# A change to a kernel

A Trainium2 kernel in raw Bass. Each change is traced through the code before it is run; then its result is given, and at the end why.

## The inputs

From the reference program:

~~~python
D_MODEL = 1024
BATCH = 1
SEQ = 256
DEPTH = 1
N_HEADS = 8
QK_NOPE_DIM = 64
QK_ROPE_DIM = 32
V_HEAD_DIM = 64
Q_LORA_RANK = 256
KV_LORA_RANK = 256
ROPE_THETA = 10000.0
ATTN_WIDTH = N_HEADS * V_HEAD_DIM
Q_BLOCK = 128
FOURIER_GROUPS = 8
FOURIER_GROUP_DIM = 64
FOURIER_WIDTH = FOURIER_GROUPS * FOURIER_GROUP_DIM
N_BRANCHES = 2
N_EXPERT_GROUPS = 4
EXPERTS_PER_GROUP = 8
N_EXPERTS = N_EXPERT_GROUPS * EXPERTS_PER_GROUP
TOP_K_INNER = 2
D_EXPERT = 256
N_ADA = 6
EPS = 1e-6
IN_SIZES = (Q_LORA_RANK, KV_LORA_RANK, QK_ROPE_DIM, FOURIER_WIDTH, N_BRANCHES * D_MODEL)
IN_SPLITS = tuple(int(v) for v in np.cumsum(IN_SIZES)[:-1])
IN_COLS = int(sum(IN_SIZES))
DEPTH_2 = 2
GRID_W = 64
CTX_LEN = 256
HEAD_DIM = 64
NA_HEADS = D_MODEL // 2 // HEAD_DIM
NA_WIN_ROWS = 8
NA_WIN_COLS = 16
DIFF_HEAD_DIM = 64
DIFF_V_DIM = 2 * DIFF_HEAD_DIM
DIFF_HEADS = D_MODEL // 2 // DIFF_V_DIM
NA_WIDTH = NA_HEADS * HEAD_DIM
DIFF_QK_WIDTH = DIFF_HEADS * 2 * DIFF_HEAD_DIM
N_MOD = 9
def setup_inputs(seed=0):
    out = dict(first_inputs(seed))
    for name, value in second_inputs(seed + 1).items():
        if name != "x":
            out[name + "_2"] = value
    return out
def setup_inputs(seed=0):
    import zlib
    import numpy as np
    out = dict(_drawn_inputs(seed))
    spreads = {}
    factors = {'g_norm_mix': 8.0,
     'g_q_lat': 8.0,
     'g_kv_lat': 8.0,
     'b_gates': 8.0,
     'g_norm_ffn': 2.821,
     'b_router_group': 6.133,
     'b_router_expert': 8.0,
     'na_rpb_2': 6.134}
    for name, (base, spread) in spreads.items():
        noise = np.random.default_rng([zlib.crc32(name.encode()), seed]).standard_normal(out[name].shape)
        drawn = base * np.exp(spread * noise) if base else spread * noise
        out[name] = __import__('jax').numpy.asarray(drawn.astype(out[name].dtype))
    for name, factor in factors.items():
        out[name] = (out[name] * factor).astype(out[name].dtype)
    return out
~~~

## The kernel

This version passes the check below. Parts that the changes do not touch are left out, as marked.

~~~python
import concourse.bass as bass
from concourse import mybir
from contextlib import ExitStack
import numpy as np
P = 128
D = 1024
KD = D // P
S = 256
TB = S // P
EPS = 1e-6
H1, NOPE, ROPE, VD = 8, 64, 32, 64
QKD = NOPE + ROPE
# ... lines 13 to 15 left out
NEXP = NG * NE8
FU = 256
D_FF = 2816
FF_UNITS = D_FF // FU
NA_H, DF_H, HD = 8, 4, 64
NKT = 2 * TB
GRID = 64
LAM_INIT = 0.2
NEG = -1e30
PAGE = 2048
SLOTS = 3
UNIT_PAGES = 3
MSLOTS = 2
ADA, FIN, MOD0, MOD1 = 0, 48, 64, 136
NMOD = 208
_o = 0
VCOL = {}
for _n, _w in (("g_mix", 8), ("g_ffn", 8), ("g_fin1", 8), ("norm_g", 48), ("g_fin2", 8), ("b_gates", 16),
               ("conv_w", 24), ("g_q", 2), ("g_kv", 2), ("c", 24), ("subln", 1)):
    VCOL[_n] = _o
    _o += _w
NVEC = _o
# ... lines 38 to 44 left out
    _n += _c
# ... lines 46 to 57 stand in the diff
    ctx = ExitStack()
    with ctx:
        def sb(name, shape, dt=f32):
            return ctx.enter_context(nc.sbuf_tensor(name, shape, dt))
        sems = {}
        def sem(name):
            if name not in sems:
                sems[name] = ctx.enter_context(nc.semaphore(name))
            return sems[name]
# ... lines 67 to 70 left out
        MACC = sb("MACC", [P, 2, 2, FU])
        HT = sb("HT", [P, KD, S])
        CT = sb("CT", [P, KD, S])
# ... lines 74 to 81 left out
        MODT = sb("MODT", [P, NMOD, 2])
        MB = sb("MB", [P, NMOD, 2])
        V = sb("V", [P, NVEC])
        CA = sb("CA", [P, KD, 3])
# ... lines 86 to 105 left out
        LAMT = sb("LAMT", [P, 8])
# ... lines 107 to 118 left out
        POSI = reg(4096, S, parts=QKD).bitcast(i32)
        ANG = reg(4352, 2, S, parts=QKD)
# ... lines 121 to 127 left out
        CSA = reg(10496, 2, S, parts=QKD)
# ... lines 129 to 134 left out
        KA = reg(1024, 4, 2 * S)
# ... lines 136 to 147 left out
        PS = [ctx.enter_context(nc.psum_tensor(f"bank{b}", [P, 512], f32)) for b in range(8)]
        ACC, GU, MODB, MISC = (0, 1, 2, 3), (4, 5), 6, 7
# ... lines 150 to 155 left out
        s_modp = sem("mod_product")
        s_tile = sem("tile_done")
        s_fa = sem("act_read_tile")
        s_fd = sem("dve_read_tile")
        s_modev = sem("mod_taken")
        s_hid = sem("hid_done")
        s_hx = sem("hid_step")
        s_mx = sem("mod_step")
        s_silu = sem("silu_done")
        s_sq = sem("norm_squares")
# ... lines 166 to 168 left out
        tiles, order = {}, []
        freed = {"act": 0, "dve": 0}
        done = [0]
        def tile(name, n, banks, reader, page=None, own=None, free=None):
            for i in range(n):
                if own is not None:
                    ready = own
                elif page is None:
                    done[0] += 1
                    ready = (s_tile, done[0])
                else:
                    ready = (s_page, (page(i) if callable(page) else page + i) + 1)
                if free is not None:
                    rel = free(i)
                else:
                    freed[reader] += 1
                    rel = ({"act": s_fa, "dve": s_fd}[reader], freed[reader])
                b = banks[i % len(banks)]
                tiles[name, i] = (b, ready, rel)
                order.append((name, i))
        PA = PAGE_AT
# ... lines 190 to 216 left out
        tile("wout", 4, (0, 1), "dve", PA["wout"])
# ... lines 218 to 236 stand in the diff
                tile(f"sa{a}", 1, ((0, 1)[a % 2],), None, free=lambda i, a=a: (sem("exp2"), a + 1))
# ... lines 238 to 273 left out
        prev_free, last = {}, {}
        for key in order:
            b, _, rel = tiles[key]
# ... lines 277 to 280 left out
        def opened(pe, name, i=0):
            if prev_free[name, i] is not None:
                pe.wait_ge(*prev_free[name, i])
            return bank(name, i)
        def filled(eng, name, i=0):
            eng.wait_ge(*tiles[name, i][1])
            return bank(name, i)
        OPERANDS = {"y": (YH, YL), "yc": (YCH, YCL)}
# ... lines 289 to 296 stand in the diff
            (HT, "y", "norm_g", 16, MOD0 + 56, MOD0 + 48, 0),
# ... lines 298 to 303 left out
        SPLITS = [sum(1 for x in NORMS[:n] if x[1] in OPERANDS) for n in range(len(NORMS) + 1)]
# ... lines 305 to 326 stand in the diff
        def _(sp):
            def page(p, i=0):
                if p >= SLOTS:
                    sp.wait_ge(s_lo, i * 2 * UNIT_PAGES + (p + 1 - SLOTS))
                sp.dma_start(raw[:, p % SLOTS, :], pages[i * 2 * UNIT_PAGES + p]).then_inc(slot[p % SLOTS], 16)
            def mod_page(m, i=0):
# ... lines 333 to 343 stand in the diff
            for p in range(PA["win_g"], PA["moe"]):
                page(p)
                if m < MOD_AT["moe"]:
                    mod_page(m)
# ... lines 348 to 363 stand in the diff
                            page(PA[name] + UNIT_PAGES * u + q, i)
                        if vectors:
                            mod_page(MOD_AT[name] + u, i)
                    units(sp, PASSES[name][6], unit)
        @block.gpsimd
        def _(pool):
            def rest(p, i=0):
                pool.wait_ge(s_hi, i * SLOTS + (p + 1))
                nc.gpsimd.tensor_tensor(WL[:, p % SLOTS, :], raw[:, p % SLOTS, :], WH[:, p % SLOTS, :].bitcast(f32),
                                        ALU.subtract).then_inc(s_lo, 1)
# ... lines 374 to 379 left out
        def _(pe):
# ... lines 381 to 389 left out
            def arrived(p, i=0):
                pe.wait_ge(s_lo, i * 2 * UNIT_PAGES + (p + 1))
# ... lines 392 to 403 stand in the diff
            def norm(n):
                ps = opened(pe, f"ss{n}")
                for k in range(KD):
                    if k % 2 == 0:
                        pe.wait_ge(s_sq, NCH * n + k // 2 + 1)
                    last = mm(ps[:, 0:S], ONES[:], XR[:, k, :], start=(k == 0), stop=(k == KD - 1))
                last.then_inc(s_tile, 1)
            def y_ready(n, k=KD - 1):
                pe.wait_ge(s_y, NCH * SPLITS[n] + k // 2 + 1)
            def linear(p, ps, x, ready=None, k_tiles=KD, wcol=FU, off=0, inc=True):
                w = shaped([a[:, 0:k_tiles * wcol] for a in arrived(p)], "p (k n) -> p k n", k=k_tiles)
                for b in range(2):
                    c = off + b * P
                    for k in range(k_tiles):
                        if ready is not None and b == 0 and k % 2 == 0:
                            ready(k)
                        last = mm3(ps[:, b * S:(b + 1) * S], [a[:, k, c:c + P] for a in w], [a[:, k, :] for a in x],
# ... lines 421 to 434 stand in the diff
                def unit(u, i, vectors):
# ... lines 436 to 439 left out
                    for j in range(2):
                        w = shaped(arrived(p + j, i), "p (k g n) -> p k g n", k=KD, g=2)
                        pe.wait_ge(s_hid, i * 4 + (2 * U + j + 1))
                        for g in range(2):
                            for k in range(KD):
                                last = mm3(PS[GU[j]][:, g * S:(g + 1) * S], [a[:, k, g, :] for a in w],
# ... lines 446 to 452 stand in the diff
                        for b in range(KD):
# ... lines 454 to 460 stand in the diff
                for b in range(8):
# ... lines 462 to 466 left out
            pe.wait_ge(sem("ones"), 1)
# ... lines 468 to 472 left out
            pe.wait_ge(sem("in_small"), 16 * N_SMALL)
# ... lines 474 to 589 left out
            for q in range(4):
                ps = opened(pe, "wout", q)
                linear(PA["wout"] + q, ps, YC,
                       ready=(lambda k: pe.wait_ge(sem("merged"), k // 2 + 1)) if q == 0 else None)
# ... lines 594 to 600 left out
            last.then_inc(s_tile, 1)
            ps = opened(pe, "ct")
            pe.wait_ge(sem("comb"), 1)
            for t in range(TB):
                last = nc.tensor.transpose(ps[0:NEXP, t * P:(t + 1) * P], RW[:, 7, t * NEXP:(t + 1) * NEXP], IDENT[:])
# ... lines 606 to 635 stand in the diff
                        ps = opened(pe, f"{nm}{q}", c)
                        for t in range(TB):
                            for k in range(KD):
# ... lines 639 to 649 stand in the diff
                for kt in range(NKT):
                    last = nc.tensor.transpose(ps[:, kt * P:(kt + 1) * P], src[:, kt * P:(kt + 1) * P], IDENT[:])
                last.then_inc(s_tile, 1)
            for a in range(NA_N + 1):
                if a < NA_N:
# ... lines 655 to 661 stand in the diff
                       start=True, stop=True).then_inc(s_tile, 1)
                if a >= 1:
# ... lines 664 to 666 left out
                    if qb == 1:
# ... lines 668 to 675 left out
                        if h % 2 == 1:
# ... lines 677 to 684 stand in the diff
                ps = opened(pe, "rotb", t)
                for q in range(2):
# ... lines 687 to 693 stand in the diff
                    if a == 0:
                        pe.wait_ge(sem("rope2"), 1)
                    for mp in range(2):
                        o = HD * mp
                        ps = opened(pe, f"sd{2 * a + mp}")
                        mm(ps[:, :], QA[o:o + HD, h, qb * P:(qb + 1) * P], KA[o:o + HD, h, :],
                           start=True, stop=True).then_inc(s_tile, 1)
# ... lines 701 to 711 left out
            for t in range(2):
                ps = opened(pe, "sssub", t)
                pe.wait_ge(sem("sub_sq"), t + 1)
                mm(ps[:, :], ONES[:], XR[:, 2 * t:2 * t + 2, :].rearrange("p a t -> p (a t)"),
                   start=True, stop=True).then_inc(s_tile, 1)
# ... lines 717 to 725 left out
            norm(8)
# ... lines 727 to 739 stand in the diff
                       ready=(lambda k: pe.wait_ge(sem("bv_done"), k // 2 + 1)) if q == 0 else None)
# ... lines 741 to 746 left out
        def _(act):
            f = nc.scalar.activation
            chain = [0]
            def link(ins):
                chain[0] += 1
                ins.then_inc(s_ac, 1)
                act.wait_ge(s_ac, chain[0])
            def free(ins, name, i=0):
# ... lines 755 to 761 stand in the diff
                for c in range(NCH):
# ... lines 763 to 768 stand in the diff
                for c in range(NCH):
# ... lines 770 to 777 left out
            def split(p, i=0):
                if p >= SLOTS:
                    act.wait_ge(s_page, i * 2 * UNIT_PAGES + (p + 1 - SLOTS))
                act.wait_ge(slot[p % SLOTS], i * (2 * UNIT_PAGES // SLOTS * 16) + 16 * (p // SLOTS + 1))
                f(WH[:, p % SLOTS, :], raw[:, p % SLOTS, :], ACT.Copy).then_inc(s_hi, 1)
            at = [0]
            def after(p):
# ... lines 785 to 791 stand in the diff
                    p = p0 + UNIT_PAGES * u
                    for j in range(2):
                        act.wait_ge(s_page, i * 2 * UNIT_PAGES + (p + j + 1))
                        f(SIL[:, j, :], PS[GU[j]][:, 0:S], ACT.Silu).then_inc(s_silu, 1)
                        if p + j + SLOTS < NPAGES:
# ... lines 797 to 808 stand in the diff
                                   (WRT[:], small["wrt"], "in_small"),
                                   (BRT[:], small["brt"].partition_broadcast(P), "in_small"),
                                   (MASK[:], small["mask"], "in_small"),
# ... lines 812 to 828 stand in the diff
            ps = filled(act, "kv")
# ... lines 830 to 833 left out
            act.wait_ge(s_fa, tiles["kv", 0][2][1])
            act.wait_ge(s_y, NCH)
            f(XR[:, 0:4, :], QL, ACT.Square).then_inc(sem("lat_sq"), 1)
            ps = filled(act, "sslat")
# ... lines 838 to 843 stand in the diff
                    j = 2 * q + b
# ... lines 845 to 871 left out
            def residual_chunk(name, page=None):
                def wait(c):
                    act.wait_ge(s_fd, tiles[name, c][2][1])
                    if page is not None and c == 0:
                        after(page)
                return wait
# ... lines 878 to 884 left out
            act.wait_ge(sem("rt_d2"), 1)
# ... lines 886 to 918 stand in the diff
# ... lines 919 to 921 left out
                if a >= 1:
                    b = a - 1
                    ps = filled(act, f"pta{b}")
# ... lines 925 to 931 stand in the diff
# ... lines 932 to 941 left out
            for t in range(2):
                act.wait_ge(s_fd, tiles[f"od{2 * t + 1}", 0][2][1])
# ... lines 944 to 971 left out
        def _(dve):
            v = nc.vector
            chain = [0]
            def link(ins):
                chain[0] += 1
                ins.then_inc(s_dc, 1)
                dve.wait_ge(s_dc, chain[0])
            def free(ins, name, i=0):
                assert tiles[name, i][2][0] == s_fd
                ins.then_inc(s_fd, 1)
            def vec(name, k, n=1):
                return V[:, VCOL[name] + k:VCOL[name] + k + n]
            def two(ps):
                return ps[:, :].rearrange("p (a t) -> p a t", a=2)
            def mod_sum(m, vectors, i=0):
                w = mraw[:, m % 2, :].rearrange("p (k n) -> p k n", k=KD)
                dve.wait_ge(mslot[m % 2], i * 16 + 16 * (m // 2 + 1))
                for k in range(KD):
                    if k:
                        dve.wait_ge(s_mx, i * 2 * (KD - 1) + ((KD - 1) * m + k))
                    for slot_v, vi in enumerate(vectors):
                        out, c = MACC[:, m % 2, slot_v, :], CA[:, k, vi:vi + 1]
                        if k == 0:
                            last = v.tensor_scalar(out, w[:, k, :], c, None, ALU.mult)
                        else:
# ... lines 997 to 1011 stand in the diff
                    dve.wait_ge(s_yf, NCH * n)
                if sc is None:
                    v.tensor_copy(NA_[:], vec(gname, goff, KD)).then_inc(sem("norm_gain"), 1)
# ... lines 1015 to 1019 left out
                dve.wait_ge(*tiles[f"ss{n}", 0][2])
# ... lines 1021 to 1033 left out
            def residual(name, coef):
                dst, col = coef
# ... lines 1036 to 1042 left out
            def modcol(c, vi=0):
                return lambda k: MODT[:, c + k, vi:vi + 1]
# ... lines 1045 to 1051 stand in the diff
                def mask(e):
# ... lines 1053 to 1056 left out
                def unit(u, i, vectors):
                    U = u0 + u
                    for j in range(2):
                        done = [hx0 + steps * (2 * u + j)]
                        def step(ins):
                            done[0] += 1
                            ins.then_inc(s_hx, 1)
                            dve.wait_ge(s_hx, i * 4 * steps + done[0])
                        dve.wait_ge(s_silu, i * 4 + (2 * U + j + 1))
                        hid = SIL[:, j, :]
                        step(v.tensor_tensor(hid, PS[GU[j]][:, S:2 * S], hid, ALU.mult))
                        if routed:
                            step(v.tensor_tensor(hid, PS[MISC][:, 0:S], hid, ALU.mult))
                        step(v.tensor_copy(HH[:, j, :], hid))
                        v.tensor_tensor(HL[:, j, :], hid, HH[:, j, :].bitcast(f32), ALU.subtract).then_inc(s_hid, 1)
                        if routed and j == 1:
# ... lines 1073 to 1079 stand in the diff
            v.memset(ZW[:], 0.0)
            v.memset(SIL[:, 0, :], 0.0).then_inc(s_hid, 1)
# ... lines 1082 to 1093 stand in the diff
            MAGIC = 1.5 * 2.0 ** 23
# ... lines 1095 to 1099 left out
            parts = []
# ... lines 1101 to 1106 left out
            for part in parts:
                link(v.scalar_tensor_tensor(out=ANG, in0=AK, scalar=-part, in1=ANG, op0=ALU.mult, op1=ALU.add))
# ... lines 1109 to 1128 stand in the diff
            for half in range(2):
# ... lines 1130 to 1135 left out
                split(QL[:, k, :], OPERANDS["yc"], k).then_inc(sem("lat_n"), 1)
# ... lines 1137 to 1146 left out
            mod_step(m + 1, (0,))
# ... lines 1148 to 1154 stand in the diff
                ps = bank("rot", t)[0:QKD, 0:w * S].rearrange("p (a t) -> p a t", a=w)
# ... lines 1156 to 1158 left out
                dve.wait_ge(*tiles["rot", t][2])
            mod_step(MOD_AT["moe"] - 1, (0,))
            v.tensor_copy(KH[NOPE:QKD, :, :], QK[NOPE:QKD, 8:9, :].broadcast_to([ROPE, H1, S])).then_inc(sem("rope1"), 1)
            def max1(h):
                ps = filled(dve, f"s{h}")
                c = 4 * (h % 2)
                v.tensor_reduce(ST[:, c:c + 2], two(ps), AX.X, ALU.max, negate=True).then_inc(sem("mx1"), 1)
# ... lines 1166 to 1203 left out
                split(G[:, k, :], OPERANDS["yc"], k).then_inc(sem("merged"), 1)
# ... lines 1205 to 1271 left out
                    link(last)
# ... lines 1273 to 1297 stand in the diff
            link(last)
# ... lines 1299 to 1324 left out
            for t in range(4):
# ... lines 1326 to 1330 left out
                free(v.tensor_tensor(x, x, tmp, ALU.add), "rotb", t)
# ... lines 1332 to 1338 stand in the diff
                    c = 4 * (a % 2) + mp
# ... lines 1340 to 1349 left out
            for a in range(DF_N + 2):
# ... lines 1351 to 1353 left out
                    normd(a - 1)
# ... lines 1355 to 1360 stand in the diff
                link(v.reciprocal(RT[:], RT[:]))
# ... lines 1362 to 1367 left out
            residual("acc_01", (HT, half_gate(MOD0 + 64, 0)))
# ... lines 1369 to 1375 stand in the diff
            for q in range(4):
# ... lines 1377 to 1382 stand in the diff
                    w = vec("conv_w", 8 * tap + k)
# ... lines 1384 to 1389 left out
            for q in range(4):
                ps = filled(dve, "cb", q)
                k = slice(2 * q, 2 * q + 2)
# ... lines 1393 to 1398 stand in the diff
            residual("acc_11", (HT, half_gate(MOD1 + 64, 0)))
# ... lines 1400 to 1408 left out
    return np.concatenate([gu, dn], axis=1)
def _cols(x):
    return np.ascontiguousarray(x, dtype=np.float32).reshape(-1, P).T
def kernel(**inputs):
# ... lines 1413 to 1416 left out
    def put(name, x, at=0, width=PAGE):
        p = PAGE_AT[name] + at
        pg[p:p + len(x), :, 0:width] = x
# ... lines 1420 to 1428 left out
        put(name, w, width=w.shape[2])
# ... lines 1430 to 1435 left out
    moe = np.concatenate([_ff_pages(a["w_expert_gate"][0, e], a["w_expert_up"][0, e], a["w_expert_down"][0, e])
# ... lines 1437 to 1442 left out
    ff("ff01", ffw[0][1])
    ff("ff10", ffw[1][0])
    ff("ff11", ffw[1][1])
    proj = _page_k(a["attn_w_in_2"][0])
    put("proj_a", proj[0:6])
    put("proj_b", proj[6:12])
    put("aout", _page_k(a["attn_w_out_2"][0]))
    bg, cg, hh = (_page_k(a["conv_w_in_2"][0][:, i * D:(i + 1) * D]) for i in range(3))
    put("cin", np.concatenate([np.stack([cg, hh], 1).reshape(8, P, PAGE), bg]))
# ... lines 1452 to 1454 left out
    acts = np.stack([tokens(a["x"]), tokens(a["ctx_2"])])
    vecs = np.concatenate([_cols(a[k]) for k in ("g_norm_mix", "g_norm_ffn", "g_norm_final", "norm_g_2", "final_g_2",
# ... lines 1457 to 1474 left out
    ang = np.concatenate([(t // GRID).astype(f32)[:, None] * inv2, (t % GRID).astype(f32)[:, None] * inv2], axis=1)
    ang = np.tile(np.repeat(ang, 2, axis=1), (1, 2)).T.astype(np.float64)
# ... lines 1477 to 1483 left out
    norm = 1.0 / np.sqrt(S * 64.0)
# ... lines 1485 to 1515 left out
~~~

## The check

Each version is built for the chip and then run in the instruction-level simulator with its race detector on. The run must end, and the outputs must be finite and agree with the reference within bounds. A version can fail by a data race, a semaphore race, a deadlock, NaN or inf, wrong values, a read of memory that it has not written, or a refusal by the build. The simulator fills memory that was never written with NaN and refuses most reads of bytes that still belong to an earlier tile. The race detector takes semaphore waits and drains, with what follows from them, as order. Queue order serves between TensorE's matmuls and transposes, except in the row-tile case below; on another engine it does not order a compute instruction's write after an earlier compute instruction's read, whatever the distance. It also counts as data races, when nothing orders them, two engines on one PSUM bank and 32-partition quadrant, reads included; two matmuls from different row tiles of one tiling mode into one bank and quadrant; and two Pool instructions in which different Q7 cores both read or both write the same 16 partitions, the cores being counted from each operand's start partition. A wait on an engine's compute instruction covers its earlier compute instructions. Most reads of SBUF or PSUM bytes last written under another tensor's name are refused, padding included.

## Change 1, to the kernel above

~~~diff
--- before.py
+++ after.py
@@ -46,12 +46,14 @@
 NPAGES = _n
 MOD_AT, _n = {}, 0
 for _name, _c in (("first", 8), ("gates", 13), ("moe", NEXP), ("ctx_ff", FF_UNITS), ("ff00", FF_UNITS),
-                  ("mixer", 7), ("ff01", FF_UNITS), ("ff10", FF_UNITS)):
+                  ("mixer", 1), ("ff01", FF_UNITS), ("ff10", FF_UNITS), ("cin", 6)):
     MOD_AT[_name] = _n
     _n += _c
 NMODP = _n
 assert 2 * NMODP == NMOD
 MOE_ADA = (FIN + 16) // 2 - MOD_AT["moe"]
+MOE_CTX = MOE_ADA + 10
+assert 2 * (MOD_AT["moe"] + MOE_CTX - 1) >= MOD0 + 16
 def build(nc, pages, mpages, acts, vecs, mbias, small):
     f32, f32r, bf16, i32 = mybir.dt.float32, mybir.dt.float32r, mybir.dt.bfloat16, mybir.dt.int32
     ALU, ACT, AX = mybir.AluOpType, mybir.ActivationFunctionType, mybir.AxisListType
@@ -218,19 +220,20 @@
         tile("ss1", 1, (MISC,), "act")
         tile("rt", 1, (0,), "dve")
         tile("ct", 1, (1,), "dve")
+        tile("ss2", 1, (MISC,), "act")
         tile("acc_moe", 4, ACC, "dve", page=lambda i: PA["moe"] + NEXP * UNIT_PAGES - 1)
-        tile("ss2", 1, (MISC,), "act")
-        tile("ss3", 1, (4,), "act")
+        tile("ss3", 1, (MISC,), "act")
         tile("ss4", 1, (MISC,), "act")
         tile("acc_ctx", 4, ACC, "dve", page=lambda i: PA["ctx_ff"] + FF_UNITS * UNIT_PAGES - 1)
+        tile("ss5", 1, (MISC,), "act")
         tile("acc_00", 4, ACC, "dve", page=lambda i: PA["ff00"] + FF_UNITS * UNIT_PAGES - 1)
-        tile("ss5", 1, (4,), "act")
+        tile("kac0", 1, (4,), "act")
         tile("ss6", 1, (MISC,), "act")
-        tile("qa", 2, (0, 1), "act", PA["proj_a"])
+        tile("kac1", 1, (5,), "act")
+        tile("kax", 2, (0, 1), "act", page=PA["proj_a"])
         for i in range(2):
-            tile(f"ka{i}", 2, ((2, 3), (4, 5))[i], "act", page=lambda j, i=i: PA["proj_a"] + 2 + i)
-        for i in range(2):
-            tile(f"va{i}", 2, ((0, 1), (2, 3))[i], "dve", page=lambda j, i=i: PA["proj_a"] + 4 + i)
+            tile(f"va{i}", 2, ((2, 3), (4, 5))[i], "dve", page=lambda j, i=i: PA["proj_a"] + 2 + i)
+        tile("qa", 2, (0, 1), "act", PA["proj_a"] + 4)
         NA_N = NA_H * TB
         for a in range(NA_N + 1):
             if a < NA_N:
@@ -289,8 +292,8 @@
         NORMS = [
             (HT, "y", "g_mix", 0, ADA + 8, ADA, 0),
             (HT, "y", "g_ffn", 0, ADA + 32, ADA + 24, 0),
+            (CT, "yc", "norm_g", 0, MOD0 + 8, MOD0, 1),
             (HT, "h", "g_fin1", 0, FIN + 8, FIN, 0),
-            (CT, "yc", "norm_g", 0, MOD0 + 8, MOD0, 1),
             (HT, "y", "norm_g", 0, MOD0 + 8, MOD0, 0),
             (CT, "yc", "norm_g", 8, MOD0 + 32, MOD0 + 24, 1),
             (HT, "y", "norm_g", 8, MOD0 + 32, MOD0 + 24, 0),
@@ -305,22 +308,28 @@
         N_SMALL, N_MID = 12, 4
         PASSES, _u = {}, 0
         for name, n, src, routed, acc, parts in (
-                ("moe", NEXP, "y", True, "acc_moe", ((MOE_ADA, (0,)), (NEXP - MOE_ADA, (1, 2)))),
-                ("ctx_ff", FF_UNITS, "yc", False, "acc_ctx", ((FF_UNITS, (1,)),)),
-                ("ff00", FF_UNITS, "y", False, "acc_00", ((FF_UNITS, (1,)),)),
+                ("moe", NEXP, "y", True, "acc_moe", ((MOE_ADA, (0,)), (MOE_CTX - MOE_ADA, (1, 2)), (NEXP - MOE_CTX, (1, 2)))),
+                ("ctx_ff", FF_UNITS, "yc", False, "acc_ctx", ((2, (1,)), (FF_UNITS - 2, (1,)))),
+                ("ff00", FF_UNITS, "y", False, "acc_00", ((2, (1,)), (FF_UNITS - 2, (1,)))),
                 ("ff01", FF_UNITS, "y", False, "acc_01", ((FF_UNITS, (1,)),)),
                 ("ff10", FF_UNITS, "y", False, "acc_10", ((FF_UNITS, (1,)),)),
                 ("ff11", FF_UNITS, "y", False, "acc_11", ((FF_UNITS, ()),))):
             PASSES[name] = (PA[name], _u, n, src, routed, acc, parts)
             _u += n
-        def units(eng, parts, unit):
+        def units(eng, parts, unit, between=()):
             u = 0
-            for n, vectors in parts:
-                with eng.Fori(0, n // 2) as i:
-                    unit(u, i, vectors)
-                    unit(u + 1, i, vectors)
+            for j, (n, vectors) in enumerate(parts):
+                if n == 2:
+                    unit(u, 0, vectors)
+                    unit(u + 1, 0, vectors)
+                else:
+                    with eng.Fori(0, n // 2) as i:
+                        unit(u, i, vectors)
+                        unit(u + 1, i, vectors)
                 if n % 2:
                     unit(u + n - 1, 0, vectors)
+                if j < len(between):
+                    between[j]()
                 u += n
         block = ctx.enter_context(nc.Block())
         @block.sync
@@ -333,11 +342,11 @@
                 if m >= MSLOTS:
                     sp.wait_ge(s_macc, i * 2 + (m + 1 - MSLOTS))
                 sp.dma_start(mraw[:, m % MSLOTS, :], mpages[i * 2 + m]).then_inc(mslot[m % MSLOTS], 16)
-            mod_page(0)
-            for p in range(SLOTS):
-                page(p)
-            for m in range(1, MOD_AT["gates"]):
+            for m in range(MOD_AT["gates"]):
                 mod_page(m)
+                if m == MOD_AT["gates"] - SLOTS:
+                    for p in range(SLOTS):
+                        page(p)
             for p in range(SLOTS, PA["win_g"]):
                 page(p)
             m = MOD_AT["gates"]
@@ -348,16 +357,15 @@
                     m += 1
             for name in ("moe", "ctx_ff", "ff00", "mixer", "ff01", "ff10", "cin", "ff11"):
                 if name == "mixer":
-                    for q in range(6):
-                        page(PA["proj_a"] + q)
-                        mod_page(MOD_AT["mixer"] + q)
-                    for m in range(MOD_AT["mixer"] + 6, MOD_AT["ff01"]):
-                        mod_page(m)
-                    for p in range(PA["proj_b"], PA["ff01"]):
+                    for p in range(PA["proj_a"], PA["ff01"]):
                         page(p)
+                    mod_page(MOD_AT["mixer"])
                 elif name == "cin":
                     for p in range(PA["cin"], PA["ff11"]):
                         page(p)
+                        m = p - PA["cin"]
+                        if m % 2 == 0 and m // 2 < NMODP - MOD_AT["cin"]:
+                            mod_page(MOD_AT["cin"] + m // 2)
                 else:
                     def unit(u, i, vectors, name=name):
                         for q in range(UNIT_PAGES):
@@ -392,12 +400,12 @@
                 return WH[:, p % SLOTS, :], WL[:, p % SLOTS, :]
             def shaped(pair, pattern, **sizes):
                 return [x.rearrange(pattern, **sizes) for x in pair]
-            def mod_product(m, i=0):
+            def mod_product(m, i=0, nv=1):
                 pe.wait_ge(s_macc, i * 2 + (m + 1))
                 if m:
                     pe.wait_ge(s_modev, i * 2 + m)
                 for b in range(2):
-                    for vi in range(2):
+                    for vi in range(nv):
                         last = mm(PS[MODB][:, 2 * b + vi:2 * b + vi + 1], MACC[:, m % 2, vi, b * P:(b + 1) * P],
                                   ONES[:, 0:1], start=True, stop=True, skip_group_check=True)
                 last.then_inc(s_modp, 1)
@@ -421,14 +429,15 @@
                                    k == 0, k == k_tiles - 1)
                 if inc:
                     last.then_inc(s_page, 1)
+                return last
             Y, YC = (YH, YL), (YCH, YCL)
-            def ff_pass(name):
+            def ff_pass(name, between=()):
                 p0, u0, n, src, routed, acc, parts = PASSES[name]
                 x = OPERANDS[src]
                 for b in range(4):
                     ps = opened(pe, acc, b)
                     mm(ps[:, :], ZW[:], ZW[:, 0:1].broadcast_to([P, 512]), start=True, stop=True, skip_group_check=True)
-                for b in (*GU, MISC):
+                for b in (*GU, MISC) if routed else GU:
                     rel = last_read[b]
                     if rel is not None:
                         pe.wait_ge(*rel)
@@ -446,7 +455,7 @@
                                            [a[:, k, :] for a in x], k == 0, k == KD - 1)
                         last.then_inc(s_page, 1)
                     if vectors:
-                        mod_product(MOD_AT[name] + u - 1, i)
+                        mod_product(MOD_AT[name] + u - 1, i, len(vectors))
                     w = shaped(arrived(p + 2, i), "p (j n) -> p j n", j=2)
                     for j in range(2):
                         pe.wait_ge(s_hid, i * 4 + (2 * U + j + 3))
@@ -454,7 +463,7 @@
                             last = mm3(PS[ACC[b // 2]][:, (b % 2) * S:(b % 2 + 1) * S],
                                        [a[:, j, b * P:(b + 1) * P] for a in w], (HH[:, j, :], HL[:, j, :]), False, True)
                     last.then_inc(s_page, 1)
-                units(pe, parts, unit)
+                units(pe, parts, unit, between)
             last_read = {}
             def before(name):
                 last_read.clear()
@@ -606,30 +615,29 @@
             last.then_inc(s_tile, 1)
             y_ready(1)
             before("acc_moe")
-            ff_pass("moe")
-            norm(2)
+            def context_norm():
+                norm(2)
+                pe.wait_ge(*tiles["ss2", 0][2])
+            ff_pass("moe", (lambda: None, context_norm))
             norm(3)
-            norm(4)
-            y_ready(3)
+            y_ready(2)
             before("acc_ctx")
-            ff_pass("ctx_ff")
+            ff_pass("ctx_ff", (lambda: norm(4),))
             y_ready(4)
             before("acc_00")
-            ff_pass("ff00")
-            norm(5)
+            ff_pass("ff00", (lambda: norm(5),))
+            mod_product(MOD_AT["mixer"] - 1)
+            y_ready(5)
+            linear(PA["proj_a"], opened(pe, "kac0"), YC, inc=False).then_inc(s_tile, 1)
             norm(6)
-            m = MOD_AT["mixer"] - 1
+            linear(PA["proj_a"] + 1, opened(pe, "kac1"), YC, inc=False).then_inc(s_tile, 1)
             for q in range(2):
-                linear(PA["proj_a"] + q, opened(pe, "qa", q), Y, ready=lambda k: y_ready(6, k))
-                mod_product(m)
-                m += 1
-            def keys(nm, base, m):
+                linear(PA["proj_a"] + q, opened(pe, "kax", q), Y, ready=(lambda k: y_ready(6, k)) if q == 0 else None)
+            def keys(nm, base):
                 for q in range(2):
                     for c, x in ((0, Y), (1, YC)):
                         linear(base + q, opened(pe, f"{nm}{q}", c), x, inc=(c == 1))
-                    if m is not None:
-                        mod_product(m + q)
-            def values(nm, base, m):
+            def values(nm, base):
                 for q in range(2):
                     w = shaped(arrived(base + q), "p (k n) -> p k n", k=KD)
                     for c, x in ((0, Y), (1, YC)):
@@ -639,11 +647,9 @@
                                 last = mm3x(ps[:, t * S:(t + 1) * S], [a[:, k, t * P:(t + 1) * P] for a in x],
                                             [a[:, k, :] for a in w], k == 0, k == KD - 1)
                     last.then_inc(s_page, 1)
-                    if m is not None:
-                        mod_product(m + q)
-            keys("ka", PA["proj_a"] + 2, m)
-            values("va", PA["proj_a"] + 4, m + 2)
-            m += 4
+            values("va", PA["proj_a"] + 2)
+            for q in range(2):
+                linear(PA["proj_a"] + 4 + q, opened(pe, "qa", q), Y)
             def turn2(name, semn, a, src):
                 ps = opened(pe, name)
                 pe.wait_ge(sem(semn), a + 1)
@@ -655,7 +661,7 @@
                     h, qb = a // TB, a % TB
                     o = HD * (h % 2)
                     if a == 0:
-                        pe.wait_ge(s_fa, tiles["ka1", 1][2][1])
+                        pe.wait_ge(s_fa, tiles["qa", 1][2][1])
                         pe.wait_ge(s_fd, tiles["va1", 1][2][1])
                     ps = opened(pe, f"sa{a}")
                     mm(ps[:, :], QA[o:o + HD, h // 2, qb * P:(qb + 1) * P], KA[o:o + HD, h // 2, :],
@@ -677,8 +683,8 @@
                             last.then_inc(sem("oa_done"), 1)
             for q in range(2):
                 linear(PA["proj_b"] + q, opened(pe, "qb", q), Y)
-            keys("kb", PA["proj_b"] + 2, None)
-            values("vb", PA["proj_b"] + 4, None)
+            keys("kb", PA["proj_b"] + 2)
+            values("vb", PA["proj_b"] + 4)
             pe.wait_ge(s_fa, tiles["kb1", 1][2][1])
             pe.wait_ge(sem("in_mid"), 16 * N_MID)
             for t in range(4):
@@ -687,7 +693,6 @@
                     x = QA[:, 2 * t + q, :] if t < 2 else KA[:, 2 * (t - 2) + q, 0:S]
                     last = mm(ps[:, q * S:(q + 1) * S], ROTB[:], x, start=True, stop=True)
                 last.then_inc(s_tile, 1)
-            mod_product(m)
             for a in range(DF_N + 1):
                 if a < DF_N:
                     h, qb = a // TB, a % TB
@@ -727,13 +732,15 @@
             y_ready(8)
             before("acc_10")
             ff_pass("ff10")
-            mod_product(NMODP - 1)
             norm(9)
             for q in range(4):
                 linear(PA["cin"] + 2 * q, opened(pe, f"cg{q}"), Y, ready=lambda k: y_ready(9, k))
                 linear(PA["cin"] + 2 * q + 1, opened(pe, f"ch{q}"), Y)
+                mod_product(MOD_AT["cin"] - 1 + q)
             for q in range(4):
                 linear(PA["cin"] + 8 + q, opened(pe, "cb", q), Y)
+                if q < 3:
+                    mod_product(MOD_AT["cin"] + 3 + q)
             for q in range(4):
                 ps = opened(pe, "cout", q)
                 linear(PA["cout"] + q, ps, YC,
@@ -755,7 +762,10 @@
                 assert tiles[name, i][2][0] is s_fa or tiles[name, i][2][0] == s_fa
                 ins.then_inc(s_fa, 1)
             def norm(n, src_ready=None):
-                src, dst, _, _, sc, sh, vi = NORMS[n]
+                norm_squares(n, src_ready)
+                norm_result(n)
+            def norm_squares(n, src_ready=None):
+                src = NORMS[n][0]
                 if n:
                     act.wait_ge(s_yf, NCH * n)
                     act.wait_ge(s_y, NCH * SPLITS[n])
@@ -763,6 +773,8 @@
                     if src_ready is not None:
                         src_ready(c)
                     f(XR[:, 2 * c:2 * c + 2, :], src[:, 2 * c:2 * c + 2, :], ACT.Square).then_inc(s_sq, 1)
+            def norm_result(n):
+                src, dst, _, _, sc, sh, vi = NORMS[n]
                 ps = filled(act, f"ss{n}")
                 free(f(RT[:, 0:S], ps[:, 0:S], ACT.Sqrt, bias=EPSC[:, 0:1], scale=1.0 / D), f"ss{n}")
                 out = HT if dst == "h" else XR
@@ -785,7 +797,7 @@
                 while at[0] <= min(p + SLOTS, NPAGES - 1):
                     split(at[0])
                     at[0] += 1
-            def ff_pass(name):
+            def ff_pass(name, between=()):
                 p0, u0, n, src, routed, acc, parts = PASSES[name]
                 assert at[0] == p0 + SLOTS
                 def unit(u, i, vectors):
@@ -797,12 +809,16 @@
                             split(p + j + SLOTS, i)
                     if p + 2 + SLOTS < NPAGES:
                         split(p + 2 + SLOTS, i)
-                units(act, parts, unit)
+                units(act, parts, unit, between)
                 at[0] = p0 + UNIT_PAGES * n + SLOTS
             def soft_exp(out, ps, bias, total):
                 return f(out, ps, ACT.Exp, bias=bias, accum_out=total)
-            for dst, src, s_in in ((V[:], vecs, "in_vecs"), (HT[:], acts[0], "in_x"), (MB[:], mbias, "in_mb"),
-                                   (POSI, small["pos"].partition_broadcast(QKD), "in_small"),
+            for dst, src, s_in in ((V[:], vecs, "in_vecs"), (HT[:], acts[0], "in_x"), (MB[:], mbias, "in_mb")):
+                act.dma_start(dst, src).then_inc(sem(s_in), 16)
+            act.wait_ge(sem("in_vecs"), 16)
+            f(CA[:].rearrange("p k v -> p v k"), V[:, VCOL["c"]:VCOL["c"] + 24].rearrange("p (v k) -> p v k", v=3),
+              ACT.Silu).then_inc(sem("silu_c"), 1)
+            for dst, src, s_in in ((POSI, small["pos"].partition_broadcast(QKD), "in_small"),
                                    (INVF[:], small["invf"], "in_small"), (WKR, small["wkr"], "in_small"),
                                    (ROTA, small["rota"], "in_small"), (IDENT[:], small["ident"], "in_small"),
                                    (DFTD, small["dftd"], "in_small"), (DFTS, small["dfts"], "in_small"),
@@ -812,17 +828,11 @@
                                    (REV[:], small["rev"].partition_broadcast(P), "in_small"),
                                    (LAMV, small["lam"].partition_broadcast(P), "in_small")):
                 act.dma_start(dst, src).then_inc(sem(s_in), 16)
-            act.wait_ge(sem("in_vecs"), 16)
-            f(CA[:].rearrange("p k v -> p v k"), V[:, VCOL["c"]:VCOL["c"] + 24].rearrange("p (v k) -> p v k", v=3),
-              ACT.Silu).then_inc(sem("silu_c"), 1)
-            after(-1)
-            act.wait_ge(sem("lam_dot"), 1)
-            f(LAMT[:, 2:4], LAMT[:, 0:2], ACT.Exp).then_inc(sem("lam_exp"), 1)
-            act.wait_ge(sem("ang"), 1)
-            f(CSA, ANG, ACT.Sin).then_inc(sem("csa"), 1)
             act.wait_ge(sem("eps"), 1)
             act.wait_ge(sem("in_x"), 16)
-            norm(0)
+            norm_squares(0)
+            after(-1)
+            norm_result(0)
             ps = filled(act, "q")
             free(f(QL[:, 0:KL, :], ps[:, :].rearrange("p (a t) -> p a t", a=2), ACT.Copy), "q")
             after(PA["win_q"])
@@ -838,6 +848,10 @@
             free(f(RT[:, :], ps[:, :], ACT.Sqrt, bias=EPSC[:, 0:1], scale=1.0 / LORA), "sslat")
             after(PA["win_f"])
             after(PA["win_f"] + 1)
+            act.wait_ge(sem("lam_dot"), 1)
+            f(LAMT[:, 2:4], LAMT[:, 0:2], ACT.Exp).then_inc(sem("lam_exp"), 1)
+            act.wait_ge(sem("ang"), 1)
+            f(CSA, ANG, ACT.Sin).then_inc(sem("csa"), 1)
             for q in range(8):
                 ps = filled(act, "g", q)
                 for b in range(2):
@@ -886,33 +900,37 @@
             f(RW[:, 1, 8:10], RW[:, 1, 8:10], ACT.Exp).then_inc(sem("rt_exp"), 1)
             act.wait_ge(sem("comb"), 1)
             act.dma_start(CT[:], acts[1]).then_inc(sem("in_ctx"), 16)
-            ff_pass("moe")
-            norm(2, residual_chunk("acc_moe"))
-            act.wait_ge(sem("in_ctx"), 16)
-            norm(3)
-            norm(4)
-            ff_pass("ctx_ff")
-            ff_pass("ff00")
-            norm(5, residual_chunk("acc_ctx"))
-            norm(6, residual_chunk("acc_00"))
+            def context_squares():
+                act.wait_ge(sem("in_ctx"), 16)
+                norm_squares(2)
+            ff_pass("moe", (context_squares, lambda: norm_result(2)))
+            norm(3, residual_chunk("acc_moe"))
+            norm_squares(4)
+            ff_pass("ctx_ff", (lambda: norm_result(4),))
+            norm_squares(5, residual_chunk("acc_ctx"))
+            ff_pass("ff00", (lambda: norm_result(5),))
+            norm_squares(6, residual_chunk("acc_00"))
             for dst, src in ((BT0, small["bt"][:, 0:BTN]), (BT1, small["bt"][:, BTN:]), (CSB, small["csb"]),
                              (ROTB[:], small["rotb"])):
                 act.dma_start(dst, src).then_inc(sem("in_mid"), 16)
             def two(ps):
                 return ps[:, :].rearrange("p (a t) -> p a t", a=2)
-            def q_and_k(kind, base):
+            def queries(kind, base):
                 for q in range(2):
                     free(f(QA[:, 2 * q:2 * q + 2, :], two(filled(act, f"q{kind}", q)), ACT.Copy, scale=HD ** -0.5),
                          f"q{kind}", q)
                     after(base + q)
-                for q in range(2):
-                    for c in range(2):
-                        nm = f"k{kind}{q}"
-                        free(f(KA[:, 2 * q:2 * q + 2, c * S:(c + 1) * S], two(filled(act, nm, c)), ACT.Copy), nm, c)
-                    after(base + 2 + q)
-                for q in range(2):
-                    after(base + 4 + q)
-            q_and_k("a", PA["proj_a"])
+            def key_half(nm, i, q, c):
+                free(f(KA[:, 2 * q:2 * q + 2, c * S:(c + 1) * S], two(filled(act, nm, i)), ACT.Copy), nm, i)
+            key_half("kac0", 0, 0, 1)
+            norm_result(6)
+            key_half("kac1", 0, 1, 1)
+            for q in range(2):
+                key_half("kax", q, q, 0)
+                after(PA["proj_a"] + q)
+            for q in range(2):
+                after(PA["proj_a"] + 2 + q)
+            queries("a", PA["proj_a"] + 4)
             for a in range(NA_N + 1):
                 if a < NA_N:
                     act.wait_ge(sem("mx2"), a + 1)
@@ -925,7 +943,13 @@
                     h, qb = b // TB, b % TB
                     f(PT2[:, h % 2, :, qb * P:(qb + 1) * P], ps[:, :].rearrange("p (a t) -> p a t", a=NKT), ACT.Copy)\
                         .then_inc(sem("pt2"), 1)
-            q_and_k("b", PA["proj_b"])
+            queries("b", PA["proj_b"])
+            for q in range(2):
+                for c in range(2):
+                    key_half(f"kb{q}", c, q, c)
+                after(PA["proj_b"] + 2 + q)
+            for q in range(2):
+                after(PA["proj_b"] + 4 + q)
             for a in range(DF_N + 1):
                 if a < DF_N:
                     for mp in range(2):
@@ -997,15 +1021,15 @@
                             last = v.scalar_tensor_tensor(out=out, in0=w[:, k, :], scalar=c, in1=out,
                                                           op0=ALU.mult, op1=ALU.add)
                     last.then_inc(s_mx if k < KD - 1 else s_macc, 1)
-            def mod_take(m, i=0):
+            def mod_take(m, i=0, nv=1):
                 dve.wait_ge(s_modp, i * 2 + (m + 1))
-                cols = (lambda x: x[:, bass.ds(i * 4 + 2 * m, 2), :]) if not isinstance(i, int) else \
-                    (lambda x: x[:, 2 * m:2 * m + 2, :])
-                v.tensor_tensor(cols(MODT), PS[MODB][:, 0:4].rearrange("p (b v) -> p b v", v=2), cols(MB),
+                cols = (lambda x: x[:, bass.ds(i * 4 + 2 * m, 2), 0:nv]) if not isinstance(i, int) else \
+                    (lambda x: x[:, 2 * m:2 * m + 2, 0:nv])
+                v.tensor_tensor(cols(MODT), PS[MODB][:, 0:4].rearrange("p (b v) -> p b v", v=2)[:, :, 0:nv], cols(MB),
                                 ALU.add).then_inc(s_modev, 1)
             def mod_step(m, vectors=(1,), i=0):
                 mod_sum(m, vectors, i)
-                mod_take(m - 1, i)
+                mod_take(m - 1, i, len(vectors))
             def norm(n):
                 src, dst, gname, goff, sc, sh, vi = NORMS[n]
                 if n:
@@ -1045,7 +1069,7 @@
             def half_gate(c, vi=0):
                 link(v.tensor_scalar(HG[:], MODT[:, c:c + KD, vi], 0.5, None, ALU.mult))
                 return lambda k: HG[:, k:k + 1]
-            def ff_pass(name):
+            def ff_pass(name, between=()):
                 p0, u0, n, src, routed, acc, parts = PASSES[name]
                 steps = 3 if routed else 2
                 hx0 = hx[0]
@@ -1073,7 +1097,7 @@
                             mask(i * 2 + (u + 1))
                     if vectors:
                         mod_step(MOD_AT[name] + u, vectors, i)
-                units(dve, parts, unit)
+                units(dve, parts, unit, between)
                 hx[0] += steps * 2 * n
             hx = [0]
             v.memset(EPSC[:], EPS).then_inc(sem("eps"), 1)
@@ -1082,12 +1106,19 @@
             v.memset(SIL[:, 1, :], 0.0).then_inc(s_hid, 1)
             v.memset(MACC[:], 0.0)
             v.memset(ONES[:], 1.0).then_inc(sem("ones"), 1)
+            dve.wait_ge(sem("in_mb"), 16)
+            dve.wait_ge(sem("in_vecs"), 16)
+            dve.wait_ge(sem("silu_c"), 1)
+            mod_sum(0, (0,))
+            for m in range(1, MOD_AT["gates"]):
+                mod_step(m, (0,))
+            mod_take(MOD_AT["gates"] - 1)
+            dve.wait_ge(s_modev, MOD_AT["gates"])
+            norm(0)
             dve.wait_ge(sem("in_small"), 16 * N_SMALL)
             for t in range(2):
                 link(v.tensor_tensor(LAMV[:, 2 * t, :], LAMV[:, 2 * t, :], LAMV[:, 2 * t + 1, :], ALU.mult))
             v.tensor_reduce(LAMT[:, 0:2], LAMV[:, 0:4:2, :], AX.X, ALU.add).then_inc(sem("lam_dot"), 1)
-            dve.wait_ge(sem("in_mb"), 16)
-            dve.wait_ge(sem("in_vecs"), 16)
             link(v.tensor_copy(AK[:, 0, :], POSI))
             link(v.tensor_scalar(ANG[:, 0, :], AK[:, 0, :], INVF[:, 0:1], None, ALU.mult))
             link(v.tensor_copy(ANG[:, 1, :], ANG[:, 0, :]))
@@ -1109,20 +1140,8 @@
             link(v.tensor_scalar(ANG[:, 0, :], ANG[:, 0, :], float(np.pi / 2), None, ALU.add))
             PI = float(np.nextafter(np.float32(np.pi), np.float32(0)))
             v.tensor_scalar(ANG, ANG, PI, -PI, ALU.min, ALU.max).then_inc(sem("ang"), 1)
-            link(v.tensor_scalar(LAMT[:, 5:6], vec("subln", 0), 1.0 - LAM_INIT, None, ALU.mult))
-            dve.wait_ge(sem("lam_exp"), 1)
-            link(v.tensor_tensor(LAMT[:, 4:5], LAMT[:, 2:3], LAMT[:, 3:4], ALU.subtract))
-            link(v.tensor_scalar(LAMT[:, 4:5], LAMT[:, 4:5], LAM_INIT, None, ALU.add))
-            dve.wait_ge(sem("silu_c"), 1)
-            mod_sum(0, (0,))
-            for m in range(1, MOD_AT["gates"]):
-                mod_step(m, (0,))
-            mod_take(MOD_AT["gates"] - 1)
-            dve.wait_ge(s_modev, MOD_AT["gates"])
-            norm(0)
             for q in range(2):
                 free(v.tensor_copy(FT[:, 2 * q:2 * q + 2, :], two(filled(dve, "f", q))), "f", q)
-            dve.wait_ge(sem("csa"), 1)
             v.memset(QK[0:NOPE, 8, :], 0.0).then_inc(sem("kr_zero"), 1)
             dve.wait_ge(*tiles["sslat", 0][2])
             link(v.reciprocal(RT[:], RT[:]))
@@ -1148,7 +1167,12 @@
             for t in range(TB):
                 free(v.tensor_copy(V1[:, t, :], filled(dve, f"v{t}")[:, :]), f"v{t}")
             mod_step(m + 2, (0,))
+            link(v.tensor_scalar(LAMT[:, 5:6], vec("subln", 0), 1.0 - LAM_INIT, None, ALU.mult))
+            dve.wait_ge(sem("lam_exp"), 1)
+            link(v.tensor_tensor(LAMT[:, 4:5], LAMT[:, 2:3], LAMT[:, 3:4], ALU.subtract))
+            link(v.tensor_scalar(LAMT[:, 4:5], LAMT[:, 4:5], LAM_INIT, None, ALU.add))
             filled(dve, "rot", 4)
+            dve.wait_ge(sem("csa"), 1)
             link(v.tensor_tensor(QK, QK, CSA[:, 0:1, :].broadcast_to([QKD, 9, S]), ALU.mult))
             for t in range(5):
                 w = 2 if t < 4 else 1
@@ -1273,25 +1297,19 @@
             last.then_inc(sem("comb"), 1)
             free(v.tensor_copy(COMBT, filled(dve, "ct")[0:NEXP, 0:S]), "ct")
             dve.wait_ge(*tiles["ct", 0][2])
-            ff_pass("moe")
+            ff_pass("moe", (lambda: None, lambda: norm(2)))
             residual("acc_moe", (HT, modcol(ADA + 40)))
-            norm(2)
             norm(3)
-            norm(4)
-            ff_pass("ctx_ff")
+            ff_pass("ctx_ff", (lambda: norm(4),))
             residual("acc_ctx", (CT, half_gate(MOD0 + 16, 1)))
-            ff_pass("ff00")
+            ff_pass("ff00", (lambda: norm(5),))
             residual("acc_00", (HT, half_gate(MOD0 + 16, 0)))
-            norm(5)
+            mod_take(MOD_AT["mixer"] - 1)
             norm(6)
-            m = MOD_AT["mixer"]
-            for q in range(4):
-                mod_step(m + q)
             for q in range(2):
                 for c in range(2):
                     ps = filled(dve, f"va{q}", c)
                     free(v.tensor_copy(VA[:, 2 * c:2 * c + 2, q * S:(q + 1) * S], two(ps)), f"va{q}", c)
-                mod_step(m + 4 + q)
             dve.wait_ge(sem("in_mid"), 16 * N_MID)
             for h in range(NA_H):
                 last = v.tensor_tensor(bias_of(h), bias_of(h), MASK[:].unsqueeze(1).broadcast_to([P, 6, GRID]), ALU.add)
@@ -1332,7 +1350,6 @@
                 dve.wait_ge(*tiles["rotb", t][2])
             v.memset(ST[:, 31:32], 0.0).then_inc(sem("rope2"), 1)
             split(XR[:, 0:4, :], OPERANDS["y"], slice(0, 4)).then_inc(sem("na_split"), 1)
-            mod_step(MOD_AT["ff01"] - 1)
             def maxd(a):
                 for mp in range(2):
                     ps = filled(dve, f"sd{2 * a + mp}")
@@ -1355,6 +1372,7 @@
                 if a >= 2 and (a - 2) % 2 == 1:
                     h = (a - 2) // 2
                     free(v.tensor_copy(MG[:, h, :], filled(dve, f"od{h}")[:, 0:S]), f"od{h}")
+            mod_sum(MOD_AT["mixer"], (1,))
             for t in range(2):
                 dve.wait_ge(*tiles["sssub", t][2])
                 k = slice(2 * t, 2 * t + 2)
@@ -1369,7 +1387,6 @@
             norm(8)
             ff_pass("ff10")
             residual("acc_10", (HT, half_gate(MOD1 + 16, 0)))
-            mod_take(NMODP - 1)
             norm(9)
             link(v.memset(UU[:, :, 0:1], 0.0))
             link(v.memset(UU[:, :, S + 1:S + 2], 0.0))
@@ -1377,6 +1394,7 @@
                 ps = filled(dve, f"ch{q}")
                 dve.wait_ge(*tiles[f"cg{q}", 0][2])
                 free(v.tensor_tensor(UU[:, 2 * q:2 * q + 2, 1:S + 1], two(ps), CG[:, 2 * q:2 * q + 2, :], ALU.mult), f"ch{q}")
+                mod_step(MOD_AT["cin"] + q)
             dve.wait_ge(*tiles["ch3", 0][2])
             for tap in range(3):
                 for k in range(KD):
@@ -1393,6 +1411,10 @@
                 free(v.tensor_tensor(BV[:, k, :], two(ps), VV[:, k, :], ALU.mult), "cb", q)
                 dve.wait_ge(*tiles["cb", q][2])
                 split(BV[:, k, :], OPERANDS["yc"], k).then_inc(sem("bv_done"), 1)
+                if q < 2:
+                    mod_step(MOD_AT["cin"] + 4 + q)
+                elif q == 2:
+                    mod_take(NMODP - 1)
             residual("cout", (HT, modcol(MOD1 + 40)))
             norm(10)
             ff_pass("ff11")
~~~

### Trace

**Step 1. The hunks in order.**
- `MOD_AT`: mixer 7→1, new `cin` 6; `MOE_CTX` added with an assert.
- Tiles: ss2 moves before acc_moe; ss3 and ss5 go to bank 7; kac0, kac1 and kax replace ka0/ka1; va moves to pages +2,+3 and qa to +4,+5 of `proj_a`.
- `NORMS`: entries 2 and 3 swap.
- `PASSES`/`units`: moe in three parts, ctx_ff and ff00 in two, `between` callbacks, and n == 2 unrolled.
- SP: mod pages ahead of weight pages; mixer and cin orders change.
- PE: `mod_product` gets `nv`; `linear` returns its last instruction; norms sit inside the passes; projection order K, V, Q.
- ACT: `norm` splits into squares and result; silu, Sin and Exp move; the key copies change.
- DVE: `mod_take` gets `nv`; the first modulation and norm(0) come earlier; mixer mod steps are removed and cin steps added.

**Step 2. Modulation counts.** The sums 8+13+32+11+11+1+11+11+6 give 104, so the assert against 208 holds. Starts: first 0, gates 8, moe 21, ctx_ff 53, ff00 64, mixer 75, ff01 76, ff10 87, cin 98. `MOE_ADA` is 11 and `MOE_CTX` 21, so the moe parts are 11, 10 and 11 units. The second assert reads 82 >= 80. Holds.

**Step 3. Does norm(2) find its modulation inside moe?** It needs columns 64..79 with vi=1, which are mods 32..39. Unit 20 runs `mod_step(41)`. Its `mod_sum` waits on `s_mx`, which covers the earlier `mod_take(39)`; the still open `mod_take(40)` writes columns 80 and 81 only. The needed columns are ordered.

**Step 4. Does `nv` drop a needed column?** Unit 11 takes mod 31 with nv=2, and PE writes all four MODB columns there. ctx_ff unit 0 takes mod 52 with nv=1. Mod 52 is MOD0+40 and +41, while the context norms and gates in the printed code stop at MOD0+39. Nothing needed is lost.

**Step 5. Bank 7 inside moe: can ss2 collide with the mask?** DVE reads `PS[MISC]` before each `s_hid` increment. PE ends unit 20 having waited `s_hid` for `2U + j + 3`, so those reads are done before norm(2) writes. Afterwards `pe.wait_ge(*tiles["ss2", 0][2])` holds the next mask matmul behind ACT's read. For kac0 and kac1 in banks 4 and 5, the last ff00 unit's `s_hid` wait covers both the silu reads and the DVE reads. No conflict.

**Step 6. Tile counters.** PE increments `s_tile` for ss2, ss3, ss4, ss5, kac0, ss6, kac1, as the table lists them. ACT frees ss2, ss3, ss4, ss5, kac0, ss6, kac1, kax0, kax1, qa0, qa1 in the same order. DVE frees acc_moe, acc_ctx, acc_00, then va. The attention wait on `tiles["qa", 1]` therefore covers the keys. Counters agree.

**Step 7. Operand buffers.** norm(4) writes Y during ctx_ff, which reads YC; moe's reads of Y ended before `residual("acc_moe")`. norm(5) writes YC during ff00, which reads Y. `norm_squares` waits `s_yf` and `s_y` before overwriting XR. With the swapped `NORMS`, SPLITS runs 0,1,2,3,3,4,5, so `y_ready(2)` waits for 12, the end of norm 2. Ordered.

**Step 8. The loops.** ctx_ff: units 0 and 1 unrolled, then `Fori(0, 4)` with units 2 and 3 at i=0 up to 8 and 9, then unit 10. Each trip advances six pages and two mod pages, matching the offsets. Eleven units, as needed.

**Step 9. cin modulation: can it block?** PE products are 97..100 in the first loop and 101..103 in the second. DVE takes 97..102 through steps 98..103, then `mod_take(103)`. SP's `mod_page(100)` at page 4 waits for sum 98, which DVE forms after ch0 from pages 0 and 1. `mod_page(103)` at page 10 waits for sum 101, formed after ch3 from page 7. No cycle.

**Step 10. The earlier start.** `mod_page(5)` waits for sum 3, which needs `silu_c`, and ACT now issues that right after the vector load. `norm_squares(0)` needs only `eps` and the inputs. ACT's later wait on `ang` follows norm(0), whose ACT half is already issued. No cycle among printed lines. Whether ANG's storage is reused before the later Sin depends on lines left out.

**Step 11. A new neighbour.** `v.memset(MACC[:], 0.0)` is now followed by `mod_sum(0, (0,))` with waits only on DMAs and `silu_c`, none of which implies that the memset finished. This is write after write on one engine, where links formerly stood between. The Trainium skill's VectorE page gives a drain between operations but warns that it is no visibility fence. The stated detector rule names a write after a read for queue order, so a report here is possible, not settled.

**Step 12. Which weights do the moved projections read?** Before, `qa` read `proj_a` pages 0 and 1, `ka` pages 2 and 3, `va` pages 4 and 5. The passing host code is `put("proj_a", proj[0:6])`, with `proj = _page_k(a["attn_w_in_2"][0])`, so these pages hold Q, K, V in that order. The changed PE code has `linear(PA["proj_a"] + q, opened(pe, "kax", q), Y` and the kac lines filling keys from pages 0 and 1, `values("va", PA["proj_a"] + 2)`, and `linear(PA["proj_a"] + 4 + q, opened(pe, "qa", q), Y)`. Does the host rotate the pages? No hunk touches the `put` line, and SP loads `for p in range(PA["proj_a"], PA["ff01"])` straight through.

Keys are thus built from the query weights, values from the key weights and queries from the value weights. All shapes are [1024, 256] pages, so nothing refuses it. Everything stays finite, and all eight neighbourhood heads get wrong scores and wrong values. `proj_b` still reads Q, K, V, so only the first half of the attention is hit.

**Step 13. Weighing.** The page mismatch is certain on every schedule and reaches HT through the attention output projection. The memset pair in step 11 would be met earlier if the detector counts it, but that is only possible. The forecast is a run that ends with finite outputs that disagree with the reference, because the `proj_a` page order changed in the kernel and not in the host packing.

Verdict before the run: it gives wrong values (chance of passing: 4 in 100).

### Result

The version failed with a data race.

~~~text
RaceCondition: Single-core race (core 0)
WRITE(MACC) without proper synchronization with prior op WRITE(MACC) which is DVE instruction #5, but this WRITE is only synchronized with DVE instructions through #0.
Prior Instruction I-10768 : DVE Memset out=[dt.float32@MACC_set:[[1024, 128], [1, 1024]]] mode=Const constant=0 
Current Instruction I-10774 : DVE TensorScalarPtr wait:S[mod_page_in_0]>=16 out=[dt.float32@MACC_set:[[1024, 128], [1, 256]]] in=[dt.float32@mraw_set:[[4096, 128], [1, 256]], dt.float32@CA_set:[[24, 128], [1, 1]]] op0=AluOpType.mult reverse0=False op1=AluOpType.bypass reverse1=False apply_transpose=False is_tensor_scalar_addr=False is_scalar_tensor_tensor=False is_tensor_tensor_scan=False negate_second_output=False  update:S[mod_step]++1
~~~

## Trying a fix

Step 11 found this: instruction #5 is `v.memset(MACC[:], 0.0)`, the TensorScalarPtr is `mod_sum(0, (0,))`'s first write, synchronized only through #0. DVE must wait on `ones`. The patch also repacks step 12's pages and declares `ss2` after `acc_moe`, likely keeping `before("acc_moe")` from selecting its release.

~~~diff
--- before.py
+++ after.py
@@ -221,6 +221,6 @@
         tile("rt", 1, (0,), "dve")
         tile("ct", 1, (1,), "dve")
+        tile("acc_moe", 4, ACC, "dve", page=lambda i: PA["moe"] + NEXP * UNIT_PAGES - 1)
         tile("ss2", 1, (MISC,), "act")
-        tile("acc_moe", 4, ACC, "dve", page=lambda i: PA["moe"] + NEXP * UNIT_PAGES - 1)
         tile("ss3", 1, (MISC,), "act")
         tile("ss4", 1, (MISC,), "act")
@@ -1107,4 +1107,5 @@
             v.memset(MACC[:], 0.0)
             v.memset(ONES[:], 1.0).then_inc(sem("ones"), 1)
+            dve.wait_ge(sem("ones"), 1)
             dve.wait_ge(sem("in_mb"), 16)
             dve.wait_ge(sem("in_vecs"), 16)
@@ -1467,5 +1468,5 @@
     ff("ff11", ffw[1][1])
     proj = _page_k(a["attn_w_in_2"][0])
-    put("proj_a", proj[0:6])
+    put("proj_a", np.concatenate([proj[2:6], proj[0:2]]))
     put("proj_b", proj[6:12])
     put("aout", _page_k(a["attn_w_out_2"][0]))
~~~

The wait on `ones` covers the earlier memset of `MACC`. Host pages become K, V, Q, as the PE reads them. Declaring `ss2` after `acc_moe` leaves every ACT, DVE and `s_tile` count unchanged and lets the pass wait for `ss1` instead. Left-out lines remain the risk: the storage under `ANG` and `QL` now lives in another order, and the banks of the `cin` tiles are unseen beside the new modulation products. A pass is somewhat more likely than not. Chance of passing: 62 in 100.

The patched version passed the check.

The pass confirms that waiting on `ones` orders the `MACC` memset before `mod_sum(0, (0,))`. That cures the race. The try's "must wait on `ones`" is too strict: any wait between the two writes that follows from the `MACC` memset, such as a `link` on it, would order them too. The pages could instead be mended in the page index of SP's loads. No run tested the page hunk or the `ss2` hunk alone, and the latter rests on a guess at `before`'s left-out lines. The patched version was not run on a chip.

## Why change 1 failed

The deciding rule comes from the check: its detector takes waits and drains as order, and queue order serves between TensorE's matmuls and transposes, except in the row-tile case. The waits left between the two writes are on DMAs and `silu_c`, and none follows from the memset.

In the passing kernel `link` calls stood there (the LAMV and ANG work). Each waits on `s_dc`, and a wait on an engine's compute instruction covers its earlier compute instructions.

Harm on a chip is unclear. The Trainium skill's VectorE page says that the DRAIN holds the next op but is no visibility fence. Its measured stale cases are read after write, and there one intervening DVE op, such as the ONES memset here, removed them.

The trace in hindsight. Step 11 found the exact pair and then left it as "possible, not settled". It treated the check's sentence on a write after a read as the whole rule. Step 13 then ranked the pair below the wrong pages, although it comes first in the program.

Step 12's page mismatch is real by the printed lines, but the failing run stopped before reaching it. The patched version reorders the host pages.

No step followed `ss2`'s new place before `acc_moe` into `ff_pass`. With `rel = last_read[b]` over `(*GU, MISC) if routed else GU`, PE would likely wait at the start of moe for `ss2`'s release. ACT gives that release only after PE's `norm(2)` inside moe, which would be a deadlock (not run, and resting on left-out lines of `before`). The patched version puts `acc_moe` back ahead of `ss2`. Steps 5 and 6 closed bank 7 and the counters without this.

To carry over. When a change takes away what stood between two writes of the same bytes on one engine other than TensorE, list the waits that formerly lay between and check that some remaining wait or drain follows from the first write. DMA and other-engine waits that do not depend on it give no order.
